# A change to a kernel

A Trainium2 kernel in Tile. Each change is traced through the code before it is run; then its result is given, and at the end why.

## The inputs

From the reference program:

~~~python
D_MODEL = 2048
BATCH = 1
SEQ = 512
DEPTH = 1
PLE_DIM = 256
RW_HEADS = 16
RW_HEAD_DIM = 64
RW_WIDTH = RW_HEADS * RW_HEAD_DIM
DECAY_LORA = 64
AAA_LORA = 64
FOX_HEADS = 16
FOX_HEAD_DIM = 64
FOX_WIDTH = FOX_HEADS * FOX_HEAD_DIM
Q_BLOCK = 128
NORM_EPS = 1e-6
GN_EPS = 64e-5
RW_COLS = 4 * RW_WIDTH + DECAY_LORA + AAA_LORA
FOX_COLS = 4 * FOX_WIDTH + FOX_HEADS
GATE_COLS = 2 * D_MODEL
N_IN = RW_COLS + FOX_COLS + GATE_COLS
kernel_name = 'hybrid_rwkv7_fox_gated_merge'
_first_inputs = setup_inputs
_narrow_inputs = setup_inputs
~~~

The reference program's inputs, by name, type and shape:

~~~text
x: float32 [1, 512, 2048]
p: float32 [1, 1, 512, 256]
norm_g: float32 [1, 2048]
w_in: float32 [1, 2048, 12432]
rw_shift_mu: float32 [1, 4224]
rw_w0: float32 [1, 1024]
rw_w_lora_up: float32 [1, 64, 1024]
rw_a0: float32 [1, 1024]
rw_a_lora_up: float32 [1, 64, 1024]
rw_k_k: float32 [1, 1024]
rw_k_a: float32 [1, 1024]
rw_r_k: float32 [1, 16, 64]
rw_ln_g: float32 [1, 1024]
rw_ln_b: float32 [1, 1024]
fox_b_f: float32 [1, 16]
w_up_rwkv: float32 [1, 1024, 2048]
w_up_fox: float32 [1, 1024, 2048]
w_out: float32 [1, 2048, 2048]
ple_proj: float32 [1, 256, 2048]
ple_gate_w: float32 [1, 2048, 2048]
ple_norm_g: float32 [1, 2048]
final_norm_g: float32 [2048]
~~~

## The kernel

This version passes the check below.

~~~python
import math
from contextlib import ExitStack
import numpy as np
import concourse.bass as bass
import concourse.tile as tile
from concourse import mybir
from concourse.masks import make_identity
F32 = mybir.dt.float32
F32R = mybir.dt.float32r
AF = mybir.ActivationFunctionType
ALU = mybir.AluOpType
AX = mybir.AxisListType
PSUM = bass.MemoryType.PSUM
DRAM = bass.MemoryType.DRAM
P = 128
T = 512
D = 2048
KT = D // P
NPAIR = 8
NC = 8
C0 = math.exp(-0.5)
NORM_EPS = 1e-6
GN_EPS = 64e-5
NEG = -3.0e38
LAST = 3
RW_ORDER = (("k", 1), ("v", 2), ("r", 0), ("g", 3))
FX_ORDER = (("k", 1), ("q", 0), ("v", 2), ("g", 3))
F2 = 10
B2 = 11
EARLY = 7
LAG = 1
PC_NG, PC_PNG, PC_FNG = 0, 16, 32
PC_MU = 48
PC_W0, PC_A0, PC_KK, PC_KA, PC_RK = 81, 89, 97, 105, 113
PC_LNG, PC_LNB = 121, 129
PC_BF = 137
PC_N = 138
LAT = 1.0
class Tensor:
    def __init__(self, eng):
        self.eng, self.t = eng, 0.0
    def matmul(self, out, lhsT, rhs, start, stop, skip=False):
        m, n = lhsT.free_size(), rhs.free_size()
        self.eng.matmul(out, lhsT, rhs, start=start, stop=stop, skip_group_check=skip)
        if rhs.dtype == F32R:
            self.t += max(m / 1.2, n / 2.4) + 3
        else:
            self.t += max(2 * m / 1.2, 4 * n / 2.4) + 6
    def transpose(self, out, in_, ident):
        self.eng.transpose(out, in_, ident)
        self.t += 110
class Streams:
    WAIT = "wait"
    def __init__(self, pe):
        self.pe, self.live = pe, []
    def spawn(self, gen):
        self.live.append([self.pe.t, gen])
    def drive(self, main):
        waiting = False
        while True:
            self.live.sort(key=lambda x: x[0])
            if self.live and (waiting or self.live[0][0] <= self.pe.t):
                one = self.live[0]
                self.pe.t = max(self.pe.t, one[0])
                try:
                    one[0] = self.pe.t + LAT * next(one[1])
                    one[0] = max(one[0], self.pe.t)
                except StopIteration:
                    self.live.remove(one)
                continue
            waiting = False
            try:
                waiting = next(main) == self.WAIT
            except StopIteration:
                break
        assert not self.live
def build(tc, a, out, dbg=None):
    nc = tc.nc
    ctx = ExitStack()
    dbg = dbg or {}
    v, s, g, dma = nc.vector, nc.scalar, nc.gpsimd, nc.sync
    keep = tc.keep_in_program_order
    pe = Tensor(nc.tensor)
    const = ctx.enter_context(tc.tile_pool(name="const", bufs=1))
    wp = ctx.enter_context(tc.tile_pool(name="wp", bufs=3))
    dr = ctx.enter_context(tc.tile_pool(name="dr", bufs=2, space=DRAM))
    act = ctx.enter_context(tc.tile_pool(name="act", bufs=32))
    psm = ctx.enter_context(tc.tile_pool(name="psm", bufs=2, space=PSUM))
    slabs = []
    AHEAD = 3
    made = [0]
    def plan(src, n, nk=KT, slab=8):
        ids = []
        for c in range(0, nk, slab):
            k = min(slab, nk - c)
            raw = [src[n, :, c * P : (c + k) * P], None]
            for j in range(0, k, 4):
                ids.append(len(slabs))
                slabs.append([raw, j, min(4, k - j), None])
        return ids
    def piece(i):
        while made[0] <= min(i + min(AHEAD, 1 + i), len(slabs) - 1):
            one = slabs[made[0]]
            raw, j, k, _ = one
            if raw[1] is None:
                w = raw[0].free_size()
                raw[1] = wp.tile([P, 1024], F32, tag="raw", bufs=2, name=f"raw{made[0]}")
                dma.dma_start(raw[1][:, :w], raw[0])
            w = k * P
            src = raw[1][:, j * P : j * P + w]
            if made[0] in w_pg[KT - 1]:
                hi, lo = (act.tile([P, 512], F32R, tag="b", name=f"{n}{made[0]}") for n in ("hi", "lo"))
            else:
                hi = wp.tile([P, 512], F32R, tag="hi", bufs=4, name=f"hi{made[0]}")
                lo = wp.tile([P, 512], F32R, tag="lo", bufs=4, name=f"lo{made[0]}")
            s.copy(hi[:, :w], src)
            v.tensor_tensor(lo[:, :w], src, hi[:, :w].bitcast(F32), op=ALU.subtract)
            one[3] = (hi, lo)
            made[0] += 1
        return slabs[i][3]
    def step(ps, w, x, start, stop):
        pe.matmul(ps, w[0], x[0], start=start, stop=False)
        pe.matmul(ps, w[0], x[1], start=False, stop=False)
        pe.matmul(ps, w[1], x[0], start=False, stop=stop)
    def product(ps, ids, xs, ts=slice(0, T)):
        n = len(xs)
        if ts != slice(0, T):
            xs = [(x[0][:, ts], x[1][:, ts]) for x in xs]
        for kt in range(n):
            hi, lo = piece(ids[kt // 4])
            k = slice((kt % 4) * P, (kt % 4 + 1) * P)
            step(ps, (hi[:, k], lo[:, k]), xs[kt], kt == 0, kt == n - 1)
            yield
    def psmain(name):
        return psm.tile([P, T], F32, tag="main", name=name)
    w_lora, w_rw, w_fx, w_gate, w_up, w_out, w_pp, w_pg = [], {}, {}, {}, {}, [], [], []
    def lay_plan():
        i0 = RW_ORDER[0][1]
        first, second = plan(a["w_lora"], 0, slab=4), plan(a["w_mix"], i0, slab=4)
        slabs[:] = [slabs[i] for pair in zip(first, second) for i in pair]
        w_lora.extend(range(0, 8, 2))
        w_rw[0, i0] = range(1, 8, 2)
        for p in range(NPAIR):
            for _, i in RW_ORDER:
                if (p, i) != (0, i0):
                    w_rw[p, i] = plan(a["w_mix"], 8 * p + i)
            for _, i in FX_ORDER:
                w_fx[p, i] = plan(a["w_mix"], 8 * p + 4 + i)
        for n in range(KT + EARLY + LAG):
            if n < KT:
                w_gate[0, n] = plan(a["w_gate"], n)
            if n >= EARLY + LAG:
                w_up[0, n - EARLY - LAG] = plan(a["w_up_rw"], n - EARLY - LAG, 8)
        for n in range(KT + 1):
            if n < KT:
                w_gate[1, n] = plan(a["w_gate"], KT + n)
            if n > 0:
                w_up[1, n - 1] = plan(a["w_up_fox"], n - 1, 8)
        for n in range(KT):
            w_out.append(plan(a["w_out"], n))
        for n in range(KT):
            if n % 4 == 0:
                w_pp.append(plan(a["w_pp"], n // 4, 8))
            if n < KT - LAST:
                w_pg.append(plan(a["w_pg"], n))
        for half in range(2):
            for n in range(KT - LAST, KT):
                w_pg.append(w_pg[KT - 1] if half == 1 and n == KT - 1 else plan(a["w_pg"], n))
    lay_plan()
    pc = const.tile([P, PC_N], F32, name="pc")
    nc.scalar.dma_start(pc, a["pc"])
    ident = const.tile([P, P], F32, name="ident")
    make_identity(nc, ident)
    ones = const.tile([P, P], F32, name="ones")
    g.memset(ones, 1.0)
    bones = const.tile([P, P], F32, name="bones")
    g.memset(bones, 0.0)
    g.memset(bones[0:64, 0:64], 1.0)
    g.memset(bones[64:128, 64:128], 1.0)
    bonesr = const.tile([P, P], F32R, name="bonesr")
    v.tensor_copy(bonesr, bones)
    incl = const.tile([P, P], F32, name="incl")
    g.affine_select(out=incl, in_=ones, pattern=[[1, P]], compare_op=ALU.is_ge, fill=0.0, base=0, channel_multiplier=-1)
    sm = const.tile([P, P], F32, name="sm")
    for h in range(2):
        hs = slice(64 * h, 64 * h + 64)
        g.affine_select(out=sm[hs, 0:64], in_=ones[hs, 0:64], pattern=[[1, 64]], compare_op=ALU.is_gt, fill=0.0, base=0, channel_multiplier=-1)
        g.affine_select(out=sm[hs, 64:128], in_=ones[hs, 0:64], pattern=[[1, 64]], compare_op=ALU.is_ge, fill=0.0, base=0, channel_multiplier=-1)
    rmask = const.tile([P, NC, 64], F32, name="rmask")
    g.memset(rmask, 1.0)
    g.memset(rmask[:, :, 0:1], 0.0)
    ninit = const.tile([P, 8, 32], F32, name="ninit")
    g.memset(ninit, 1.0)
    for q in range(4):
        qs = slice(32 * q, 32 * q + 32)
        g.affine_select(out=ninit[qs], in_=ninit[qs], pattern=[[-1, 8], [1, 32]], compare_op=ALU.is_equal, fill=0.0, base=-8 * q, channel_multiplier=0)
    stack = const.tile([P, 64], F32, name="stack")
    for h in range(2):
        v.tensor_copy(stack[64 * h : 64 * h + 64], ident[64 * h : 64 * h + 64, 64 * h : 64 * h + 64])
    mhalf = const.tile([P, NC], F32, name="mhalf")
    g.memset(mhalf, -0.5)
    omu = const.tile([P, 33], F32, name="omu")
    v.tensor_scalar(omu, pc[:, PC_MU : PC_MU + 33], -1.0, 1.0, op0=ALU.mult, op1=ALU.add)
    hwa = const.tile([P, 16], F32, name="hwa")
    v.tensor_scalar(hwa, pc[:, PC_W0 : PC_W0 + 16], 0.5, None, op0=ALU.mult)
    omka = const.tile([P, 8], F32, name="omka")
    v.tensor_scalar(omka, pc[:, PC_KA : PC_KA + 8], -1.0, 1.0, op0=ALU.mult, op1=ALU.add)
    def rsqrt_mean(pool, ps, dst):
        m = pool.tile([P, T], F32, tag="sq", bufs=2, name="rs_m")
        y2 = pool.tile([P, T], F32, tag="sq", bufs=2, name="rs_y2")
        v.tensor_scalar(m, ps, 1.0 / D, NORM_EPS, op0=ALU.mult, op1=ALU.add)
        s.activation(dst, m, AF.Ln)
        s.activation(dst, dst, AF.Exp, scale=-0.5)
        v.tensor_tensor(y2, dst, dst, op=ALU.mult)
        v.tensor_tensor(y2, y2, m, op=ALU.mult)
        v.tensor_scalar(y2, y2, -0.5, 1.5, op0=ALU.mult, op1=ALU.add)
        v.tensor_tensor(dst, dst, y2, op=ALU.mult)
    rb = const.tile([P, T], F32, name="rb")
    las = [const.tile([P, T], F32R, name=f"la{h}") for h in range(2)]
    cq = const.tile([P, 4, 16], F32, name="cq")
    cdr = dr.tile([16, T], F32, tag="cdr", bufs=1, name="cdr")
    ydr_rw = [dr.tile([P, T], F32, tag=f"yrw{p}", bufs=1, name=f"yrw{p}") for p in range(NPAIR)]
    ydr_fx = [dr.tile([P, T], F32, tag=f"yfx{p}", bufs=1, name=f"yfx{p}") for p in range(NPAIR)]
    sigp = ctx.enter_context(tc.tile_pool(name="sigp", bufs=2))
    mix = ExitStack()
    psx = mix.enter_context(tc.tile_pool(name="psx", bufs=1, space=PSUM))
    def shifted(pool, ps, mi, dst):
        zt = pool.tile([P, T + 1], F32, tag="zt", bufs=1, name=f"zt{mi}")
        g.memset(zt[:, 0:1], 0.0)
        v.tensor_tensor(zt[:, 1 : T + 1], ps, rb, op=ALU.mult)
        s.activation(dst, zt[:, 1 : T + 1], AF.Copy, scale=omu[:, mi : mi + 1])
        v.scalar_tensor_tensor(dst, zt[:, 0:T], pc[:, PC_MU + mi : PC_MU + mi + 1], dst, op0=ALU.mult, op1=ALU.add)
    xs = []
    small = {}
    def prelude():
        pre = ExitStack()
        xin = pre.enter_context(tc.tile_pool(name="xin", bufs=2))
        wf = xin.tile([P, 256], F32, bufs=1, name="wf")
        wfs = xin.tile([P, KT, 48], F32R, bufs=1, name="wfs")
        wf3 = wf.rearrange("p (k c) -> p k c", c=16)
        nc.scalar.dma_start(wf, a["w_fl"])
        g.memset(wfs[:, :, 16:32].bitcast(F32), 0.0)
        acc = xin.tile([P, T], F32, bufs=1, name="acc")
        ps_l, ps_r = psmain("lora"), psmain("rw0_0")
        ps_f = psx.tile([P, T], F32, tag="A", bufs=2, name="fl")
        xt0 = []
        def load(kt):
            xt = xin.tile([P, T], F32, tag="xt", bufs=8, name=f"x{kt}")
            dma.dma_start(xt, a["xT"][kt])
            xh = act.tile([P, T], F32R, tag="b", name=f"xh{kt}")
            xl = act.tile([P, T], F32R, tag="b", name=f"xl{kt}")
            gcol = pc[:, PC_NG + kt : PC_NG + kt + 1]
            s.activation(xh, xt, AF.Copy, scale=gcol)
            v.scalar_tensor_tensor(xl, xt, gcol, xh.bitcast(F32), op0=ALU.mult, op1=ALU.subtract)
            xs.append((xh, xl))
            if kt == 0:
                xt0.append(xt)
            else:
                sq = xin.tile([P, T], F32, tag="sq", bufs=2, name=f"sq{kt}")
                s.activation(sq, xt, AF.Square)
                g.tensor_tensor(acc, acc, sq, op=ALU.add)
        for kt in range(KT):
            while len(xs) <= min(kt + kt // 2, KT - 1):
                load(len(xs))
            if kt == 0:
                piece(0)
                s.copy(wfs[:, :, 0:16], wf3)
                v.tensor_tensor(wfs[:, :, 32:48], wf3, wfs[:, :, 0:16].bitcast(F32), op=ALU.subtract)
                s.activation(acc, xt0[0], AF.Square)
            if kt == 12:
                ps = psx.tile([P, T], F32, tag="A", bufs=2, name="ssq")
                pe.matmul(ps, ones, acc, start=True, stop=True)
                rsqrt_mean(xin, ps, rb)
            flags = (kt == 0, kt == KT - 1)
            k = slice((kt % 4) * P, (kt % 4 + 1) * P)
            for ids, ps in ((w_lora, ps_l), (w_rw[0, RW_ORDER[0][1]], ps_r)):
                hi, lo = piece(ids[kt // 4])
                step(ps, (hi[:, k], lo[:, k]), xs[kt], *flags)
            both = [(ps_f[0:48], wfs[:, kt], xs[kt][0]), (ps_f[0:16], wfs[:, kt, 0:16], xs[kt][1])]
            for i, one in enumerate(both if kt < KT - 1 else both[::-1]):
                pe.matmul(*one, start=(kt == 0 and i == 0), stop=(kt == KT - 1 and i == 1))
            yield
        la = xin.tile([P, T], F32, bufs=1, name="la")
        shifted(xin, ps_l, 32, la)
        s.activation(la[0:64], la[0:64], AF.Tanh)
        for h in range(2):
            hs, ho = slice(64 * h, 64 * h + 64), slice(64 - 64 * h, 128 - 64 * h)
            s.copy(las[h][hs], la[hs])
            v.tensor_tensor(las[h][ho], la[hs], las[h][hs].bitcast(F32), op=ALU.subtract)
        zf = sigp.tile([P, T], F32, tag="sg", bufs=2, name="zf")
        v.tensor_tensor(zf[0:16], ps_f[0:16], rb[0:16], op=ALU.mult)
        zl = sigp.tile([P, T], F32, tag="sg", bufs=2, name="zl")
        v.tensor_tensor(zl[0:16], ps_f[32:48], rb[32:48], op=ALU.mult)
        v.tensor_tensor(zf[0:16], zf[0:16], zl[0:16], op=ALU.add)
        v.tensor_scalar(zf[0:16], zf[0:16], pc[0:16, PC_BF : PC_BF + 1], None, op0=ALU.add)
        pre.close()
        small["zf"], small["ps_r"] = zf, ps_r
    def forget_gates():
        zf = small["zf"]
        yield 9400
        pt = psx.tile([P, 4, 16], F32, tag="A", bufs=2, name="zft")
        for i in range(4):
            pe.transpose(pt[:, i, :], zf[0:16, i * P : (i + 1) * P], ident[0:16, 0:16])
        fl = b2("fl")
        u, e, q, w, lf = (fl[:, 64 * n : 64 * n + 64].rearrange("p (i h) -> p i h", h=16) for n in range(5))
        v.tensor_copy(u, pt)
        s.activation(e, u, AF.Abs)
        s.activation(e, e, AF.Exp, scale=-1.0)
        v.tensor_scalar(q, e, 2.0, None, op0=ALU.add)
        v.reciprocal(q, q)
        v.tensor_tensor(e, e, q, op=ALU.mult)
        v.tensor_tensor(q, e, e, op=ALU.mult)
        g.memset(w, 2.0 / 19)
        for n in range(17, 0, -2):
            v.tensor_tensor(w, w, q, op=ALU.mult)
            v.tensor_scalar(w, w, 2.0 / n, None, op0=ALU.add)
        v.tensor_tensor(w, w, e, op=ALU.mult)
        v.scalar_tensor_tensor(lf, u, 0.0, w, op0=ALU.min, op1=ALU.subtract)
        yield 18000
        pcq = psx.tile([P, 4, 16], F32, tag="A", bufs=2, name="pcq")
        for i in range(4):
            for j in range(i + 1):
                pe.matmul(pcq[:, i, :], incl if j == i else ones, lf[:, j, :], start=(j == 0), stop=(j == i))
        v.tensor_copy(cq, pcq)
        yield 2400
        pcr = psx.tile([16, T], F32, tag="A", bufs=2, name="pcr")
        for i in range(4):
            pe.transpose(pcr[:, i * P : (i + 1) * P], cq[:, i, :], ident)
        cr = sigp.tile([P, T], F32, tag="sg", bufs=2, name="cr")
        v.tensor_copy(cr[0:16], pcr)
        dma.dma_start(cdr, cr[0:16])
    def b2(name):
        return big.tile([P, T], F32, tag="b2", bufs=B2, name=name)
    def b4(shape, name):
        return big.tile(shape, F32, tag="b4", bufs=7, name=name)
    def psa(shape, name):
        return psx.tile(shape, F32, tag="A", bufs=2, name=name)
    def c3(t):
        return t.rearrange("p (c t) -> p c t", t=64)
    def need(z, *names):
        while any(n not in z for n in names):
            yield 450
    def rw_mixer(p, z):
        col = lambda base: pc[:, base + p : base + p + 1]
        half = lambda h: slice(64 * h, 64 * h + 64)
        yield 6500 if p == 0 else 0
        sig, aa = b2(f"sig{p}"), b2(f"aa{p}")
        lur = big.tile([P, 256], F32, tag="lur", bufs=1, name=f"lur{p}")
        luh = big.tile([P, 256], F32R, tag="luh", bufs=1, name=f"luh{p}")
        dma.dma_start(lur, a["lup"][p])
        s.copy(luh, lur)
        lul = small["lul"]
        for h in range(2):
            cs = slice(P * h, P * h + P)
            v.tensor_tensor(lul[half(h), cs], lur[half(h), cs], luh[half(h), cs].bitcast(F32), op=ALU.subtract)
        yield 4700
        for h, (dst, hc) in enumerate(((sig, p), (aa, 8 + p))):
            cs = slice(P * h, P * h + P)
            ps = psa([P, T], f"lo{h}_{p}")
            pe.matmul(ps, luh[:, cs], las[h], start=True, stop=False)
            pe.matmul(ps, lul[:, cs], las[h], start=False, stop=True)
            s.activation(dst, ps, AF.Tanh, scale=0.5, bias=hwa[:, hc : hc + 1])
            v.tensor_scalar(dst, dst, 0.5, 0.5, op0=ALU.mult, op1=ALU.add)
        lcs = b2(f"lcs{p}")
        v.tensor_tensor_scan(lcs, rmask.rearrange("p c t -> p (c t)"), sig, 0.0, op0=ALU.mult, op1=ALU.add)
        pw = big.tile([P, NC, 65], F32, tag="pw", bufs=1, name=f"pw{p}")
        g.memset(pw[:, :, 0:1], 1.0)
        s.activation(pw[:, :, 1:65], c3(lcs), AF.Exp, scale=-C0)
        s.activation(lcs, lcs, AF.Exp, scale=C0)
        ip = lcs
        pcs = big.tile([P, 2, NC, 1], F32, tag="pcs", bufs=2, name=f"pcs{p}")[64:128]
        for h in range(2):
            v.tensor_copy(pcs[:, h], pw[half(h), :, 64:65])
        yield from need(z, "k")
        k = z["k"]
        kr, kr2, kp = b2(f"kr{p}"), b2(f"kr2{p}"), b2(f"kp{p}")
        s.activation(kr, k, AF.Copy, scale=col(PC_KK))
        s.activation(kr2, kr, AF.Square)
        ar = b4([P, 2, NC, 64], f"ar{p}")
        v.tensor_tensor(ar[:, 0], pw[:, :, 0:64], c3(kr), op=ALU.mult)
        v.tensor_tensor(kr, kr, aa, op=ALU.mult)
        v.tensor_tensor(kr, kr, ip, op=ALU.mult)
        s.activation(aa, aa, AF.Identity, scale=col(PC_KA), bias=omka[:, p : p + 1])
        v.tensor_tensor(k, k, aa, op=ALU.mult)
        v.tensor_tensor(kp, k, ip, op=ALU.mult)
        bdb, bdk = small["bd", 0], small["bd", 1]
        for h in range(2):
            s.copy(bdb[half(h), :, half(h)], c3(kr)[half(h)])
        for h in range(2):
            s.copy(bdk[half(h), :, half(h)], c3(kp)[half(h)])
        yield 9500 if p == 0 else 4500
        pn = psa([P, 4, 2], f"pn{p}")
        for j in range(4):
            pe.matmul(pn[:, j], kr2[:, j * P : (j + 1) * P], bones[:, 0:128:64], start=True, stop=True)
        n2 = big.tile([P, NC, 1], F32, tag="ns2", bufs=2, name=f"ns2{p}")
        n1 = n2.rearrange("p c o -> p (c o)")
        for h in range(2):
            for par in range(2):
                v.tensor_scalar(n1[half(h), par:NC:2], pn[half(par), :, h], 1e-24, -1.0, op0=ALU.max, op1=ALU.mult)
        v.reciprocal(n1, n1)
        ms, mi = b2(f"ms{p}"), b2(f"mi{p}")
        for dst, cs in ((ms, slice(0, 64)), (mi, slice(64, 128))):
            g.tensor_tensor(c3(dst), sm[:, cs].unsqueeze(1).to_broadcast([P, NC, 64]),
                            n2.to_broadcast([P, NC, 64]), op=ALU.mult)
        av, ba, ka = (b4([P, NC, P], f"{n}{p}") for n in ("av", "ba", "ka"))
        def token_major(name, pieces):
            ps = psa([P, 4, 2, 64], f"{name}{p}")
            for j in range(4):
                pe.transpose(ps[:, j], pieces(j), ident)
            return ps
        def by_heads(dst, ps):
            for h in range(2):
                for par in range(2):
                    s.copy(dst[half(h), par:NC:2], ps[half(par), :, h])
        by_heads(av[:, :, 0:64], token_major("at", lambda j: ar[:, 0, 2 * j : 2 * j + 2].rearrange("p c t -> p (c t)")))
        yield 5000 if p == 0 else 2000
        ps = token_major("bt", lambda j: kr[:, j * P : (j + 1) * P])
        for h in range(2):
            for par in range(2):
                v.tensor_tensor(ba[half(h), par:NC:2, 64:128], ps[half(par), :, h],
                                n2[half(h), par:NC:2].to_broadcast([64, 4, 64]), op=ALU.mult)
        yield 1400
        by_heads(ka[:, :, 64:128], token_major("kt", lambda j: kp[:, j * P : (j + 1) * P]))
        yield from need(z, "v")
        vv = z["v"]
        yield 3500
        vst = c3(b2(f"vst{p}"))
        by_heads(vst, token_major("vt", lambda j: vv[:, j * P : (j + 1) * P]))
        vbd = small["bd", 4]
        for h in range(2):
            s.copy(vbd[half(h), :, half(h)], vst[half(h)])
        yield from need(z, "r")
        r = z["r"]
        v.tensor_tensor(ar[:, 1], pw[:, :, 1:65], c3(r), op=ALU.mult)
        v.scalar_tensor_tensor(r, r, col(PC_RK), k, op0=ALU.mult, op1=ALU.mult)
        rh, rl = (big.tile([P, T], F32R, tag="b2", bufs=B2, name=f"rk{n}{p}") for n in "hl")
        s.copy(rh, r)
        v.tensor_tensor(rl, r, rh.bitcast(F32), op=ALU.subtract)
        yield 3500
        lt = c3(b2(f"lt{p}"))
        lak, mt = small["bd", 2], small["bd", 3]
        smb = lambda cs, n: sm[:, cs].unsqueeze(1).to_broadcast([P, 4, 64])[n]
        for q in range(2):
            cs = slice(4 * q, 4 * q + 4)
            ps = psa([P, 4, P], f"gb{p}_{q}")
            for j in range(4):
                pe.matmul(ps[:, j], bdb[:, 4 * q + j], ar[:, :, 4 * q + j], start=True, stop=True)
            v.tensor_tensor(lt[:, cs], ps[:, :, 0:64], c3(ms)[:, cs], op=ALU.mult)
            v.tensor_tensor(ba[:, cs, 0:64], ps[:, :, 64:128], c3(mi)[:, cs], op=ALU.mult)
            yield 900
        ldr = dr.tile([32, 32, 32], F32, tag="ldr", name=f"ldr{p}")
        mdr = dr.tile([32, 32, 32], F32, tag="mdr", name=f"mdr{p}")
        blocks = [(h, b, slice(64 * h + 32 * b, 64 * h + 32 * b + 32), 16 * b + 8 * h) for h in range(2) for b in range(2)]
        for h, b, bs, i in blocks:
            dma.dma_start(ldr[i : i + 8].rearrange("c i t -> i c t"), lt[bs, :, 32 * b : 32 * b + 32])
        lr = b4([P, 32, 32], f"lr{p}")
        dma.dma_start(lr, ldr.unsqueeze(0).to_broadcast([4, 32, 32, 32]).rearrange("g q i t -> g q (i t)"))
        for q in range(2):
            cs = slice(4 * q, 4 * q + 4)
            ps = psa([P, 4, P], f"gk{p}_{q}")
            for j in range(4):
                pe.matmul(ps[:, j], bdk[:, 4 * q + j], ar[:, :, 4 * q + j], start=True, stop=True)
            for h in range(2):
                v.tensor_tensor(lak[half(h), cs, half(h)], ps[half(h), :, 0:64],
                                smb(slice(0, 64), half(h)), op=ALU.mult)
            v.tensor_tensor(ka[:, cs, 0:64], ps[:, :, 64:128], smb(slice(64, 128), slice(0, P)), op=ALU.mult)
            yield 900
        ps = psa([P, T], f"bo{p}")
        pe.matmul(ps, bonesr, rh, start=True, stop=False)
        pe.matmul(ps, bonesr, rl, start=False, stop=True)
        bv = b2(f"bv{p}")
        v.tensor_tensor(bv, ps, vv, op=ALU.mult)
        yield 500
        ps = psa([P, NC, 64], f"rv{p}")
        for c in range(NC):
            pe.matmul(ps[:, c], lak[:, c], vst[:, c], start=True, stop=True)
        s.copy(av[:, :, 64:128], ps)
        yield from need(z, "g")
        sg = b2(f"sg{p}")
        s.activation(sg, z["g"], AF.Tanh, scale=0.5)
        v.scalar_tensor_tensor(sg, sg, 1.0, z["g"], op0=ALU.add, op1=ALU.mult)
        nn = big.tile([P, 8, 32], F32, tag="nn", bufs=1, name=f"nn{p}")
        tp = big.tile([P, 8, 32], F32, tag="tp", bufs=1, name=f"tp{p}")
        yield 4450
        keep(v.tensor_tensor(tp, ninit[:, :, 0:1].to_broadcast([P, 8, 32]), lr[:, 0:1, :].to_broadcast([P, 8, 32]), op=ALU.mult))
        v.tensor_tensor(nn, ninit, tp, op=ALU.add)
        for j in range(1, 31):
            if j % 4 == 3:
                yield 1750
            m = 31 - j
            v.tensor_tensor(tp[:, :, 0:m], nn[:, :, j : j + 1].to_broadcast([P, 8, m]),
                            lr[:, j : j + 1, j + 1 : 32].to_broadcast([P, 8, m]), op=ALU.mult)
            v.tensor_tensor(nn[:, :, j + 1 : 32], nn[:, :, j + 1 : 32], tp[:, :, 0:m], op=ALU.add)
        dma.dma_start(mdr.rearrange("q (g r) t -> g q (r t)", r=8), nn.rearrange("p r t -> p (r t)"))
        for h, b, bs, i in blocks:
            dma.dma_start(mt[bs, :, bs], mdr[i : i + 8].rearrange("c i t -> i c t"))
        x3 = big.tile([P, NC, 32], F32, tag="x3", bufs=1, name=f"x3{p}")
        lo, up = (lambda h: slice(64 * h, 64 * h + 32)), (lambda h: slice(64 * h + 32, 64 * h + 64))
        yield 11000
        for h in range(2):
            keep(v.transpose(x3[lo(h)], mt[lo(h), :, lo(h)]))
        yield 12500
        ps = psa([P, NC, 32], f"x3{p}")
        for c in range(NC):
            for h in range(2):
                pe.matmul(ps[up(h), c], lt[lo(h), c, 32:64], x3[lo(h), c], start=True, stop=True)
        for h in range(2):
            s.copy(x3[up(h)], ps[up(h)])
        yield 1700
        ps = psa([P, NC, 32], f"x4{p}")
        for c in range(NC):
            for h in range(2):
                pe.matmul(ps[lo(h), c], x3[up(h), c], mt[up(h), c, up(h)], start=True, stop=True)
        for h in range(2):
            v.tensor_copy(mt[lo(h), :, up(h)], ps[lo(h)])
        yield 2000
        bua, buv = bdb, bdk
        for q in range(2):
            cs = slice(4 * q, 4 * q + 4)
            ps = psa([P, 4, P], f"u{p}_{q}")
            for j in range(4):
                pe.matmul(ps[:, j], mt[:, 4 * q + j], av[:, 4 * q + j], start=True, stop=True)
            for dst, at in ((bua, slice(0, 64)), (buv, slice(64, 128))):
                for h in range(2):
                    s.copy(dst[half(h), cs, half(h)], ps[half(h), :, at])
            yield 2000
        tr = b4([P, NC, P], f"tr{p}")
        py = []
        for q in range(2):
            j0 = 1 - q
            cs = slice(4 * q + j0, 4 * q + 4)
            ps = psa([P, 4, P], f"tr{p}_{q}")
            for j in range(j0, 4):
                pe.matmul(ps[:, j], bua[:, 4 * q + j], ba[:, 4 * q + j], start=True, stop=True)
            v.tensor_tensor(tr[:, cs, 0:64], ps[:, j0:, 0:64], ar[:, 1, cs], op=ALU.add)
            v.tensor_tensor(tr[:, cs, 64:128], ps[:, j0:, 64:128],
                            stack.unsqueeze(1).to_broadcast([P, 4 - j0, 64]), op=ALU.add)
            yield 300
            one = psx.tile([P, 4, P], F32, tag="Y", bufs=2, name=f"py{p}_{q}")
            for j in range(4):
                c = 4 * q + j
                pe.matmul(one[:, j], ba[:, c], buv[:, c], start=j == 0, stop=False, skip=True)
                pe.matmul(one[:, j], ka[:, c], vbd[:, c], start=False, stop=c == 0, skip=True)
            py.append(one)
            yield 900
        for c in range(1, NC):
            st = small["st", c % 2]
            before = py[(c - 1) // 4][64:128, (c - 1) % 4]
            s.activation(st[0:64, 0:64], before[:, 0:64], AF.Copy, scale=pcs[:, 0, c - 1])
            v.tensor_scalar(st[64:128, 64:128], before[:, 64:128], pcs[:, 1, c - 1], None, op0=ALU.mult)
            yield 1600
            pe.matmul(py[c // 4][:, c % 4], tr[:, c], st, start=False, stop=True, skip=True)
            yield 300
        yc, sq = b2(f"yc{p}"), b2(f"ysq{p}")
        y4 = yc.rearrange("p (j d) -> p j d", d=P)
        for q in range(2):
            for par in range(2):
                s.copy(y4[half(par), 2 * q : 2 * q + 2], py[q][0:64, par:4:2])
        mean = big.tile([P, NC, 1], F32, tag="mean", bufs=1, name=f"mean{p}")
        var = big.tile([P, NC], F32, tag="var", bufs=1, name=f"var{p}")
        rst = big.tile([P, NC, 1], F32, tag="rst", bufs=1, name=f"rst{p}")
        nt = big.tile([P, NC], F32, tag="nt", bufs=1, name=f"nt{p}")
        m1 = mean.rearrange("p c o -> p (c o)")
        r1 = rst.rearrange("p c o -> p (c o)")
        v.tensor_reduce(m1, c3(yc), axis=AX.X, op=ALU.add)
        v.tensor_scalar(m1, m1, 1.0 / 64, None, op0=ALU.mult)
        v.tensor_tensor(c3(yc), c3(yc), mean.to_broadcast([P, NC, 64]), op=ALU.subtract)
        s.activation(sq, yc, AF.Square)
        v.tensor_reduce(var, c3(sq), axis=AX.X, op=ALU.add)
        v.tensor_scalar(var, var, 1.0 / 64, GN_EPS, op0=ALU.mult, op1=ALU.add)
        g.tensor_tensor(r1, var, mhalf, op=ALU.pow)
        v.tensor_tensor(nt, r1, r1, op=ALU.mult)
        v.tensor_tensor(nt, nt, var, op=ALU.mult)
        v.tensor_scalar(nt, nt, -0.5, 1.5, op0=ALU.mult, op1=ALU.add)
        v.tensor_tensor(r1, r1, nt, op=ALU.mult)
        v.tensor_tensor(c3(yc), c3(yc), rst.to_broadcast([P, NC, 64]), op=ALU.mult)
        yield 13000
        ps = psa([P, T], f"yt{p}")
        for j in range(4):
            pe.transpose(ps[:, j * P : (j + 1) * P], yc[:, j * P : (j + 1) * P], ident)
        yt = b2(f"yt{p}")
        s.activation(yt, ps, AF.Identity, scale=col(PC_LNG), bias=col(PC_LNB))
        v.tensor_tensor(yt, yt, bv, op=ALU.add)
        v.scalar_tensor_tensor(yt, yt, 0.5, sg, op0=ALU.mult, op1=ALU.mult)
        dma.dma_start(ydr_rw[p], yt)
    def f2(name, bufs=None):
        return big.tile([P, T], F32, tag="f2", bufs=F2, name=name)
    def psf(shape, name):
        return psx.tile(shape, F32, tag="F", bufs=1, name=name)
    def fox_mixer(p, z):
        vt = f2(f"fvt{p}").rearrange("p (j d) -> p j d", d=P)
        done = []
        def token_major():
            ps = psf([P, 4, P], f"fvt{p}")
            for j in range(4):
                pe.transpose(ps[:, j], z["v"][:, j * P : (j + 1) * P], ident)
            s.copy(vt, ps)
            done.append(1)
        yield from need(z, "k", "q")
        q, k = z["q"], z["k"]
        qs, ks = ([big.tile([P, T], F32R, tag="f2", bufs=F2, name=f"{n}{p}_{h}") for h in range(2)] for n in ("qs", "ks"))
        kl = [small["kl", h] for h in range(2)]
        for h in range(2):
            hs, ho = slice(64 * h, 64 * h + 64), slice(64 - 64 * h, 128 - 64 * h)
            s.copy(qs[h][hs], q[hs])
            v.tensor_tensor(qs[h][ho], q[hs], qs[h][hs].bitcast(F32), op=ALU.subtract)
            s.copy(ks[h][hs], k[hs])
            s.copy(ks[h][ho], k[hs])
            v.tensor_tensor(kl[h][hs], k[hs], ks[h][hs].bitcast(F32), op=ALU.subtract)
            yield 1400
        o = f2(f"fo{p}")
        blocks = [(h, i) for h in range(2) for i in range(4)]
        cb, dds, pos = {}, {}, {}
        def fetch(h):
            cb[h] = big.tile([P, T], F32, tag="cb", bufs=1, name=f"cb{2 * p + h}")
            dma.dma_start(cb[h], cdr[2 * p + h : 2 * p + h + 1, :].to_broadcast([P, T]))
        def decays(h, i):
            hd, n = 2 * p + h, (i + 1) * P
            dd = dds[h, i] = big.tile([P, T], F32, tag="dd", bufs=2, name=f"dd{hd}_{i}")
            g.tensor_scalar(dd[:, :n], cb[h][:, :n], -1.0, cq[:, i, hd : hd + 1], op0=ALU.mult, op1=ALU.add)
            g.affine_select(out=dd[:, n - P : n], in_=dd[:, n - P : n], pattern=[[-1, P]], compare_op=ALU.is_ge,
                            fill=NEG, base=0, channel_multiplier=1)
        def weights(h, i):
            hd, n, dd = 2 * p + h, (i + 1) * P, dds[h, i]
            nm = big.tile([P, 2], F32, tag="nm", bufs=4, name=f"nm{hd}_{i}")
            lg = psf([P, T], f"lg{hd}_{i}")
            pe.matmul(lg[:, :n], qs[h][:, i * P : n], ks[h][:, 0:n], start=True, stop=False)
            pe.matmul(lg[:, :n], qs[h][:, i * P : n], kl[h][:, 0:n], start=False, stop=True)
            v.tensor_tensor_reduce(dd[:, :n], lg[:, :n], dd[:, :n], -1.0, 3.4e38, op0=ALU.add, op1=ALU.min,
                                   accum_out=nm[:, 0:1])
            s.activation(dd[:, :n], dd[:, :n], AF.Exp, scale=-1.0, bias=nm[:, 0:1], accum_out=nm[:, 1:2])
            v.reciprocal(nm[:, 1:2], nm[:, 1:2])
            s.activation(dd[:, :n], dd[:, :n], AF.Copy, scale=nm[:, 1:2])
        fetch(0)
        yield 4000
        decays(0, 0)
        yield 1500
        weights(0, 0)
        for b, (h, i) in enumerate(blocks):
            hs, n = slice(64 * h, 64 * h + 64), (i + 1) * P
            if (h, i) == (0, 3):
                fetch(1)
                yield 4000
            if b < 7:
                decays(*blocks[b + 1])
                yield 1500
                weights(*blocks[b + 1])
            yield 2600 if b < 7 else 5500
            ps = psf([P, 4, P], f"pT{2 * p + h}_{i}")
            for j in range(i + 1):
                pe.transpose(ps[:, j], dds[h, i][:, j * P : (j + 1) * P], ident)
            pt = big.tile([P, 4, P], F32, tag="pt", bufs=2, name=f"pt{2 * p + h}_{i}")
            s.copy(pt[:, 0 : i + 1], ps[:, 0 : i + 1])
            yield 2600
            if not done:
                yield from need(z, "v")
                yield 700
                token_major()
                yield 1500
            if i == 0:
                pos[h] = psx.tile([P, T], F32, tag="O", bufs=1, name=f"po{p}_{h}")
            for j in range(i + 1):
                pe.matmul(pos[h][:, i * P : n], vt[:, j], pt[:, j], start=(j == 0), stop=(j == i))
            if i == 3:
                s.copy(o[hs], pos[h][hs])
        yield from need(z, "g")
        sg = f2(f"fsg{p}")
        s.activation(sg, z["g"], AF.Tanh)
        v.scalar_tensor_tensor(sg, sg, 1.0, z["g"], op0=ALU.add, op1=ALU.mult)
        y = f2(f"fy{p}")
        v.tensor_tensor(y, o, sg, op=ALU.mult)
        dma.dma_start(ydr_fx[p], y)
    def split(pool, src, name):
        hi = pool.tile([P, T], F32R, tag="b", name=f"{name}h")
        lo = pool.tile([P, T], F32R, tag="b", name=f"{name}l")
        s.copy(hi, src)
        v.tensor_tensor(lo, src, hi.bitcast(F32), op=ALU.subtract)
        return hi, lo
    def main():
        nonlocal big
        yield from prelude()
        big = mix.enter_context(tc.tile_pool(name="big", bufs=2))
        for i in range(5):
            t = small["bd", i] = big.tile([P, NC, P], F32, tag=f"bd{i}", bufs=1, name=f"bd{i}")
            g.memset(t, 0.0)
        for i in range(2):
            t = small["st", i] = big.tile([P, P], F32, tag=f"st{i}", bufs=1, name=f"st{i}")
            g.memset(t, 0.0)
            t = small["kl", i] = big.tile([P, T], F32R, tag=f"kl{i}", bufs=1, name=f"kl{i}")
            g.memset(t.bitcast(F32), 0.0)
        t = small["lul"] = big.tile([P, 256], F32R, tag="lul", bufs=1, name="lul")
        g.memset(t.bitcast(F32), 0.0)
        streams.spawn(forget_gates())
        for p in range(NPAIR):
            z = {}
            streams.spawn(rw_mixer(p, z))
            for name, i in RW_ORDER:
                if (p, i) == (0, RW_ORDER[0][1]):
                    ps = small["ps_r"]
                else:
                    ps = psmain(f"rw{p}_{name}")
                    yield from product(ps, w_rw[p, i], xs)
                zt = b2(f"z{name}{p}")
                shifted(big, ps, 8 * i + p, zt)
                z[name] = zt
            z = {}
            streams.spawn(fox_mixer(p, z))
            for name, i in FX_ORDER:
                ps = psmain(f"fx{p}_{name}")
                yield from product(ps, w_fx[p, i], xs)
                zt = f2(f"fz{name}{p}")
                if name in "qg":
                    v.scalar_tensor_tensor(zt, ps, 0.125 if name == "q" else 0.5, rb, op0=ALU.mult, op1=ALU.mult)
                else:
                    v.tensor_tensor(zt, ps, rb, op=ALU.mult)
                z[name] = zt
        def gate(half, n, pool, tag, bufs):
            ps = psmain(f"gate{half}_{n}")
            yield from product(ps, w_gate[half, n], xs)
            sg = pool.tile([P, T], F32, tag=tag, bufs=bufs, name=f"gsg{half}_{n}")
            v.tensor_tensor(sg, ps, rb, op=ALU.mult)
            s.activation(sg, sg, AF.Sigmoid)
            sgs[half, n] = sg
        sgs, sdr = {}, []
        for n in range(EARLY):
            yield from gate(0, n, sigp, "sg", 2)
            sdr.append(dr.tile([P, T], F32, tag=f"sdr{n}", bufs=1, name=f"sdr{n}"))
            dma.dma_start(sdr[n], sgs[0, n])
        yield Streams.WAIT
        mix.close()
        if "y_rw" in dbg:
            for p in range(NPAIR):
                dma.dma_start(dbg["y_rw"][p], ydr_rw[p])
                dma.dma_start(dbg["y_fox"][p], ydr_fx[p])
        late = ctx.enter_context(tc.tile_pool(name="late", bufs=39))
        pss = ctx.enter_context(tc.tile_pool(name="pss", bufs=2, space=PSUM))
        def branch(half, ydr):
            ys = []
            for p in range(NPAIR):
                yt = late.tile([P, T], F32, tag="yin", bufs=2, name=f"yin{half}_{p}")
                dma.dma_start(yt, ydr[p])
                ys.append(split(late, yt, f"y{half}_{p}"))
            return ys
        merged = []
        y0 = branch(0, ydr_rw)
        for n in range(EARLY, KT + EARLY + LAG):
            if n < KT:
                yield from gate(0, n, late, "b", 39)
            m = n - EARLY - LAG
            if m < 0:
                continue
            ps = psmain(f"up0_{m}")
            yield from product(ps, w_up[0, m], y0)
            if m < EARLY:
                sg = sigp.tile([P, T], F32, tag="sg", bufs=2, name=f"sgb{m}")
                dma.dma_start(sg, sdr[m])
            else:
                sg = sgs[0, m]
            mm = late.tile([P, T], F32, tag="b", name=f"m{m}")
            v.tensor_tensor(mm, ps, sg, op=ALU.mult)
            merged.append(mm)
        ms = []
        y1 = branch(1, ydr_fx)
        for n in range(KT + 1):
            if n < KT:
                yield from gate(1, n, sigp, "sg", 2)
            if n == 0:
                continue
            ps = psmain(f"up1_{n - 1}")
            yield from product(ps, w_up[1, n - 1], y1)
            sg = sgs[1, n - 1]
            v.tensor_tensor(sg, ps, sg, op=ALU.mult)
            v.tensor_tensor(merged[n - 1], merged[n - 1], sg, op=ALU.add)
        if "merged" in dbg:
            for n in range(KT):
                dma.dma_start(dbg["merged"][n], merged[n])
        for n in range(KT):
            ms.append(split(act, merged[n], f"mg{n}"))
        x2d = [dr.tile([P, T], F32, tag=f"x2d{n}", bufs=1, name=f"x2d{n}") for n in range(KT)]
        acc = late.tile([P, T], F32, tag="acc", bufs=1, name="acc2")
        xg, pin = [], []
        def square_sum(acc, x, n):
            if n == 0:
                s.activation(acc, x, AF.Square)
                return
            sq = late.tile([P, T], F32, tag="sq", bufs=2, name=f"sq_{n}")
            s.activation(sq, x, AF.Square)
            g.tensor_tensor(acc, acc, sq, op=ALU.add)
        for n in range(KT):
            ps = psmain(f"wo{n}")
            yield from product(ps, w_out[n], ms)
            xr = late.tile([P, T], F32, tag="yin", bufs=2, name=f"xr{n}")
            dma.dma_start(xr, a["xT"][n])
            x2 = late.tile([P, T], F32, tag="b", name=f"x2_{n}")
            v.tensor_tensor(x2, ps, xr, op=ALU.add)
            gcol = pc[:, PC_PNG + n : PC_PNG + n + 1]
            hi = late.tile([P, T], F32R, tag="b", name=f"x2h{n}")
            lo = late.tile([P, T], F32R, tag="b", name=f"x2l{n}")
            s.activation(hi, x2, AF.Copy, scale=gcol)
            v.scalar_tensor_tensor(lo, x2, gcol, hi.bitcast(F32), op0=ALU.mult, op1=ALU.subtract)
            xg.append((hi, lo))
            square_sum(acc, x2, n)
            dma.dma_start(x2d[n], x2)
            if n == KT - 4:
                for i in range(2):
                    pr = late.tile([P, T], F32, tag="yin", bufs=2, name=f"pin{i}")
                    dma.dma_start(pr, a["pT"][i])
                    pin.append(split(late, pr, f"pin{i}"))
        def embedding(n):
            pp = pss.tile([P, T], F32, tag="s", bufs=5, name=f"pp{n}")
            hi, lo = piece(w_pp[n // 4][n % 4 // 2])
            for i in range(2):
                c = slice((n % 2 * 2 + i) * P, (n % 2 * 2 + i + 1) * P)
                step(pp, (hi[:, c], lo[:, c]), pin[i], i == 0, i == 1)
            return pp
        root = late.tile([P, 3, 4], F32, tag="root", bufs=1, name="root")
        rb2 = late.tile([P, T], F32, tag="rbx", bufs=1, name="rb2")
        acc3 = late.tile([P, T], F32, tag="acc", bufs=1, name="acc3")
        accs = [acc3[:, 0:256], acc3[:, 256:512]]
        x3s, pps = [], []
        for n in range(KT):
            x3s.append(act.tile([P, T], F32, tag="b", name=f"x3_{n}"))
            dma.dma_start(x3s[n], x2d[n])
        def square_half(h, x, n):
            sq = accs[h]
            if n > 0:
                sq = late.tile([P, 256], F32, tag="sq3", bufs=3, name=f"sq3_{n}_{h}")
            s.activation(sq, x, AF.Square)
            if 0 < n < KT - 1:
                g.tensor_tensor(accs[h], accs[h], sq, op=ALU.add)
            return sq
        def ple(n, ids, ts):
            w = ts.stop - ts.start
            ps = psmain(f"pg{n}_{ts.start}")
            yield from product(ps[:, :w], ids, xg, ts)
            if n == KT - 1:
                part_sum(ts.start // 256)
            if n == 0:
                pq = pss.tile([P, T], F32, tag="q", bufs=1, name="ssq2")
                pe.matmul(pq, ones, acc, start=True, stop=True)
                rsqrt_mean(late, pq, rb2)
            sg = sigp.tile([P, T], F32, tag="sg", bufs=2, name=f"psg{n}_{ts.start}")
            x = x3s[n][:, ts]
            v.tensor_tensor(sg[:, :w], ps[:, :w], rb2[:, ts], op=ALU.mult)
            s.activation(sg[:, :w], sg[:, :w], AF.Sigmoid)
            v.tensor_tensor(sg[:, :w], pps[n][:, ts], sg[:, :w], op=ALU.mult)
            v.tensor_tensor(x, x, sg[:, :w], op=ALU.add)
            for h in range(2):
                if ts.start <= 256 * h < ts.stop:
                    small["sq", h] = square_half(h, x3s[n][:, 256 * h : 256 * h + 256], n)
            s.activation(x, x, AF.Copy, scale=pc[:, PC_FNG + n : PC_FNG + n + 1])
        def part_sum(h):
            pq = pss.tile([P, 2], F32, tag="q", bufs=1, name=f"ssq4{h}")
            for i in range(2):
                pe.matmul(pq[:, i : i + 1], accs[h][:, i * P : (i + 1) * P], ones[:, 0:1], start=True, stop=True)
            v.tensor_scalar(root[:, 0, 2 * h : 2 * h + 2], pq, 1.0 / D, NORM_EPS, op0=ALU.mult, op1=ALU.add)
        def final(h):
            m, r, w = (root[:, i, 2 * h : 2 * h + 2] for i in range(3))
            pq = pss.tile([P, 2], F32, tag="q", bufs=1, name=f"ssq3{h}")
            for i in range(2):
                pe.matmul(pq[:, i : i + 1], small["sq", h][:, i * P : (i + 1) * P], ones[:, 0:1], start=True, stop=True)
            v.scalar_tensor_tensor(m, pq, 1.0 / D, m, op0=ALU.mult, op1=ALU.add)
            g.tensor_tensor(r, m, mhalf[:, 0:2], op=ALU.pow)
            v.tensor_tensor(w, r, r, op=ALU.mult)
            v.scalar_tensor_tensor(w, w, -0.5, m, op0=ALU.mult, op1=ALU.mult)
            v.scalar_tensor_tensor(r, w, 1.5, r, op0=ALU.add, op1=ALU.mult)
            dg = late.tile([P, 2, P], F32, tag="dg", bufs=1, name=f"dg{h}")
            v.tensor_scalar(dg[:, 0], ident, r[:, 0:1], None, op0=ALU.mult)
            s.activation(dg[:, 1], ident, AF.Copy, scale=r[:, 1:2])
            yield 5000
            pb = pss.tile([P, 2, P], F32, tag="q", bufs=1, name=f"pb{h}")
            for i in range(2):
                pe.matmul(pb[:, i], ones, dg[:, i], start=True, stop=True)
            rb3 = late.tile([P, T], F32, tag="yin", bufs=2, name=f"rb3{h}")[:, 0:256]
            pb = pb.rearrange("p i t -> p (i t)")
            s.copy(rb3, pb)
            for n in range(0, KT, 2):
                both = act.tile([P, 2, 256], F32, tag="b", name=f"out{n}_{h}")
                for i in range(2):
                    x = x3s[n + i][:, 256 * h : 256 * h + 256]
                    if n % 4 == 2 and i == 1:
                        g.tensor_tensor(both[:, i], x, rb3, op=ALU.mult)
                    else:
                        v.tensor_tensor(both[:, i], x, pb, op=ALU.mult)
                (nc.scalar if h == 1 and n % 4 else dma).dma_start(
                    out[n : n + 2, :, 256 * h : 256 * h + 256].rearrange("n p t -> p n t"), both)
                if h == 0:
                    yield 400
        def last_norm(h):
            yield 3400 if h == 0 else 0
            yield from final(h)
        for n in range(KT - LAST):
            if n % 4 == 0:
                pps += [embedding(n + i) for i in range(4)]
            yield from ple(n, w_pg[n], slice(0, T))
        if len(pps) < KT:
            pps += [embedding(KT - 4 + i) for i in range(4)]
        for h in range(2):
            for i in range(LAST):
                yield from ple(KT - LAST + i, w_pg[KT - LAST + h * LAST + i], slice(256 * h, 256 * h + 256))
            streams.spawn(last_norm(h))
        yield Streams.WAIT
    big = None
    streams = Streams(pe)
    with tc.manual_schedule(engines={mybir.EngineType.PE}):
        streams.drive(main())
    ctx.close()
def _tiles(w):
    k, n = w.shape
    return np.ascontiguousarray(w.reshape(k // P, P, n // P, P).transpose(2, 1, 0, 3)).reshape(n // P, P, k)
def _cols(x):
    return np.asarray(x).reshape(-1, P).T
def layout(i):
    f = {k: np.asarray(x) for k, x in i.items()}
    w = f["w_in"][0]
    rw, fx, gt = w[:, :4224], w[:, 4224:8336], w[:, 8336:]
    mix = []
    for p in range(NPAIR):
        mix += [rw[:, j * 1024 + p * P : j * 1024 + (p + 1) * P] for j in range(4)]
        mix += [fx[:, j * 1024 + p * P : j * 1024 + (p + 1) * P] for j in range(4)]
    pc = np.zeros((P, PC_N), np.float32)
    def put(c, x):
        x = _cols(x)
        pc[:, c : c + x.shape[1]] = x
    put(PC_NG, f["norm_g"][0])
    put(PC_PNG, f["ple_norm_g"][0])
    put(PC_FNG, f["final_norm_g"])
    put(PC_MU, f["rw_shift_mu"][0])
    for c, n in ((PC_W0, "rw_w0"), (PC_A0, "rw_a0"), (PC_KK, "rw_k_k"), (PC_KA, "rw_k_a"), (PC_RK, "rw_r_k"),
                 (PC_LNG, "rw_ln_g"), (PC_LNB, "rw_ln_b")):
        put(c, f[n][0].reshape(-1))
    pc[0:16, PC_BF] = f["fox_b_f"][0]
    return {
        "xT": np.ascontiguousarray(f["x"][0].T).reshape(KT, P, T),
        "pT": np.ascontiguousarray(f["p"][0, 0].T).reshape(2, P, T),
        "pc": pc,
        "lup": np.stack([np.tile(f[n][0].reshape(64, NPAIR, P).transpose(1, 0, 2), (1, 2, 1))
                         for n in ("rw_w_lora_up", "rw_a_lora_up")], 2).reshape(NPAIR, P, 2 * P),
        "w_lora": _tiles(rw[:, 4096:]),
        "w_fl": np.ascontiguousarray(fx[:, 4096:].reshape(KT, P, 16).transpose(1, 0, 2)).reshape(P, KT * 16),
        "w_mix": _tiles(np.concatenate(mix, 1)),
        "w_gate": _tiles(gt),
        "w_up_rw": _tiles(f["w_up_rwkv"][0]),
        "w_up_fox": _tiles(f["w_up_fox"][0]),
        "w_out": _tiles(f["w_out"][0]),
        "w_pg": _tiles(f["ple_gate_w"][0]),
        "w_pp": _tiles(f["ple_proj"][0]).reshape(4, 4, P, 2 * P).transpose(0, 2, 1, 3).reshape(4, P, 8 * P),
    }
def kernel(**inputs):
    import concourse.bacc as bacc
    from concourse.bass_utils import run_bass_kernel_spmd
    nc = bacc.Bacc("TRN2", target_bir_lowering=False, num_devices=1, dynamic_dma_scratch_size=1024)
    arrays, aps = {}, {}
    for name, x in layout(inputs).items():
        x = np.ascontiguousarray(x)
        arrays[f"in_{name}"] = x
        aps[name] = nc.dram_tensor(f"in_{name}", x.shape, mybir.dt.from_np(x.dtype), kind="ExternalInput").ap()
    out = nc.dram_tensor("out_T", (KT, P, T), F32, kind="ExternalOutput").ap()
    with tile.TileContext(nc) as tc:
        build(tc, aps, out)
    r = run_bass_kernel_spmd(nc, [arrays], core_ids=[0])
    got = r.results[0]["out_T"]
    return np.ascontiguousarray(got.reshape(D, T).T).reshape(1, T, D)
~~~

## The check

Each version is built for the chip and then run in the instruction-level simulator with its race detector on. The run must end, and the outputs must be finite and agree with the reference within bounds. A version can fail by a data race, a semaphore race, a deadlock, NaN or inf, wrong values, a read of memory that it has not written, or a refusal by the build. The simulator fills memory that was never written with NaN and refuses most reads of bytes that still belong to an earlier tile. Tile gives a tile its slot at its first write; tiles of one tag take their slots in the order in which the code first writes them, while other ready work may be reordered; a deadlock over slots is found when the kernel is built. The race detector takes semaphore waits and drains, with what follows from them, as order. Queue order serves between TensorE's matmuls and transposes, except in the row-tile case below; on another engine it does not order a compute instruction's write after an earlier compute instruction's read, whatever the distance. It also counts as data races, when nothing orders them, two engines on one PSUM bank and 32-partition quadrant, reads included; two matmuls from different row tiles of one tiling mode into one bank and quadrant; and two Pool instructions in which different Q7 cores both read or both write the same 16 partitions, the cores being counted from each operand's start partition. A wait on an engine's compute instruction covers its earlier compute instructions. Most reads of SBUF or PSUM bytes last written under another tensor's name are refused, padding included.

## Change 1, to the kernel above

~~~diff
--- before.py
+++ after.py
@@ -36,6 +36,7 @@
 PC_BF = 137
 PC_N = 138
 LAT = 1.0
+NEAR = 1200
 class Tensor:
     def __init__(self, eng):
         self.eng, self.t = eng, 0.0
@@ -55,11 +56,16 @@
         self.pe, self.live = pe, []
     def spawn(self, gen):
         self.live.append([self.pe.t, gen])
+    def due(self):
+        t = self.pe.t
+        if self.live[0][0] > t:
+            return False
+        return t >= self.live[0][0] + NEAR or not any(t < one[0] <= t + NEAR for one in self.live[1:])
     def drive(self, main):
         waiting = False
         while True:
             self.live.sort(key=lambda x: x[0])
-            if self.live and (waiting or self.live[0][0] <= self.pe.t):
+            if self.live and (waiting or self.due()):
                 one = self.live[0]
                 self.pe.t = max(self.pe.t, one[0])
                 try:
@@ -384,6 +390,8 @@
         v.tensor_tensor(k, k, aa, op=ALU.mult)
         v.tensor_tensor(kp, k, ip, op=ALU.mult)
         bdb, bdk = small["bd", 0], small["bd", 1]
+        while p > 0 and ("py", p - 1) not in small:
+            yield 450
         for h in range(2):
             s.copy(bdb[half(h), :, half(h)], c3(kr)[half(h)])
         for h in range(2):
@@ -543,6 +551,7 @@
                 pe.matmul(one[:, j], ka[:, c], vbd[:, c], start=False, stop=c == 0, skip=True)
             py.append(one)
             yield 900
+        small["py", p] = True
         for c in range(1, NC):
             st = small["st", c % 2]
             before = py[(c - 1) // 4][64:128, (c - 1) % 4]
~~~

### Trace

1. The diff, hunk by hunk.
 - `NEAR = 1200` is a new Python constant; it touches no buffer.
 - `due()` replaces `self.live[0][0] <= self.pe.t` in `drive`. It alters when streams emit their instructions, hence the TensorE program order and the first-write order of tags `b2`, `b4`, `f2`, `A`, `Y`, `F`, `O`.
 - `rw_mixer` polls `("py", p - 1) not in small` before its copies into `bdb` and `bdk` (`bd0`, `bd1`).
 - `small["py", p] = True` follows the two `py` blocks. No operand, shape or bank is new.

2. `due()` termination. With `live[0]` at 1000 and another stream at 1500, t = 1000 defers; main adds about 648 per three-matmul `step` (3 × 216), and at t = 1648 the other stream is no longer above t, so `live[0]` runs. The worst case ends at `live[0][0] + NEAR` plus one step, near 1.85 µs late. When main yields WAIT, `due()` is bypassed. `self.live[0]` on an empty list cannot occur, because `self.live and` precedes it.

3. Can the poll spin for ever? For p = 0 it is skipped. For p = 1 the key `("py", 0)` is set by a stream spawned earlier, whose own `need` names come from main's z tiles. During polling main keeps advancing, since each `yield 450` returns control once t is below the stream's time. A poller always lies within `NEAR`, yet once t passes it, it stops counting. Mixer 7's flag is set and never awaited. No cycle of generators exists.

4. Does the emitted order keep `bd0` and `bd1` right? Mixer p-1 writes them as `bua, buv = bdb, bdk` in its `u` blocks, and reads them in `bua[:, 4 * q + j]` and `buv[:, c]`, the last in `py` q = 1. The flag comes after that. Mixer p's copies are therefore emitted after every reader, and Tile orders the write after the reads. Zero off-diagonal blocks are untouched by both users.

5. Other persistent buffers of the mixer. `vbd` is written by p after the poll, while its last reader at p-1 is `py`. `lak` and `mt` at p-1 are last read in `rv` and `u`, also before the flag. `st0`/`st1` are used after the flag, but p needs its recursion and yields of about 50 µs before its own chain, against 13 µs for p-1. `lul` is written by p before the poll; its p-1 readers are the `lo` matmuls, emitted long before.

6. Tag `b4`, 7 slots. `ar` of p precedes the poll. Live then at p-1: `ar, av, ba, ka, lr`, with `tr` appearing only after `lr` is dead. That makes 6 in all. After the flag only `tr` remains, and p adds `av, ba, ka, lr`: 6.

7. Tag `b2`, 11 slots, the tight one. During polling: `kr, kr2, kp`, `zk`, `zv`, perhaps `zr`, against p-1's `lt, bv, sg`: 9. After the flag p-1 holds `bv, sg, yc`, plus briefly `ysq` or `yt`: 4. Mixer p before the r step holds `kr, kp, zk, zv, ms, mi, zr`: 7, total 11. At `lt` it holds `zv, ms, mi, vst, rh, rl, lt`: 7, again 11 inside the `yt` block. Could `zg` make 12? It is produced around 15 µs after `zr`, whereas `lt` and both `gb` blocks come about 5 µs after it, freeing `ms` and `mi`. It fits, without spare.

8. The fox stream has no guard on `kl0`/`kl1`. A pair takes roughly 83 µs of main products plus about 24 µs of stream work. Fox p+1 writes `kl` about 128 µs after fox p's phase starts. Fox p's last `kl` read, `weights(1, 3)`, needs 21 + 56 µs plus some 26 deferrals; at 1 µs each, about 103 µs, and at the 1.85 bound about 125. The order holds, narrowly only at the bound. `f2` overlap is small then.

9. Forget gates: the stream needs about 30 µs to write `cq` and `cdr`, and fox 0 fetches after about 65 µs. Deferral of three yields does not invert them.

10. PSUM banks: main 2, A 2, Y 2, F 1, O 1, still 8. Two streams run back to back share `A`, but each block fills and empties its tile before yielding, so only stalls follow. The Trainium skill states that matmuls start and complete in program order.

11. Weighing: the riskiest new access is the early `s.copy(bdb[half(h), :, half(h)], ...)`, closed by the `("py", p - 1)` poll. Residual risk is a slot cycle in `b2` or a `kl` inversion from drifted timing; neither is reached by the counts. A pass is the forecast.

Verdict before the run: it passes the check (chance of passing: 77 in 100).

### Result

The version passed the check.

## Why change 1 passed

A near version produced NaN or inf:

~~~text
NonfiniteError: dt.float32@yc3_5475_set:[[512, 128], [1, 512]]_acted has 445 nonfinite elements, 0.67901611328125%
~~~

From that version to this one:

~~~diff
--- before.py
+++ after.py
@@ -391,4 +391,6 @@
         v.tensor_tensor(kp, k, ip, op=ALU.mult)
         bdb, bdk = small["bd", 0], small["bd", 1]
+        while p > 0 and ("py", p - 1) not in small:
+            yield 450
         for h in range(2):
             s.copy(bdb[half(h), :, half(h)], c3(kr)[half(h)])
@@ -550,4 +552,5 @@
             py.append(one)
             yield 900
+        small["py", p] = True
         for c in range(1, NC):
             st = small["st", c % 2]
~~~

`bd0` and `bd1` are single persistent tiles with two uses: `s.copy(bdb[half(h), :, half(h)], c3(kr)[half(h)])` early in mixer p, and `bua, buv = bdb, bdk` late in mixer p-1. Tile orders accesses as they are emitted, so it cannot repair a stream emitted too early: the values go wrong with no race.

This version holds because `while p > 0 and ("py", p - 1) not in small` keeps mixer p's copies out until mixer p-1 runs its own `small["py", p] = True`, after it has emitted the last matmuls that read `bua` and `buv`. That follows from the code.

The near version differs only in lacking these two pieces, and it gave nonfinite elements in the `_acted` result of `yc3`. The poll does nothing unless a mixer reaches it before the flag is set, so in the near version some mixer's copies into `bd0` and `bd1` were emitted too early. For `yc3` these were likely mixer 4's before mixer 3's `tr` or `py` matmuls, or mixer 3's before mixer 2's `u` copies. The message does not name the pair. The kernel before change 1 had the same unguarded copies; emission timing alone protected it, and `due()` shifts that timing.

On a chip. No chip run of this version is shown, and a pass in the simulator leaves that open.

The trace in hindsight. Step 4 decided it, with step 3 showing that the poll ends; step 11 names the same access and line.

Step 5 is false in one number: "yields of about 50 µs". From the flag to its own chain, mixer p yields 69.3 µs, 12.25 of it in the seven recursion pauses; the 13.3 µs of mixer p-1 stays well inside.

Step 7's "around 15 µs after `zr`" is a guess, and its "about 5 µs after it" holds only if mixer p is already waiting for `zr`; if `zr` came during the poll, as step 7 allows, 14.9 µs of yields lie between the poll's end and the first `gb` block. Step 8's "about 24 µs of stream work" is low: by the costs in `Tensor`, the two mixers of a pair add about 29 µs, which puts the next `kl` write later. Step 8's 56 µs and 26 yields recount correctly, and the stream's own TensorE time does not come on top of them, since `one[0] = self.pe.t + LAT * next(one[1])` reads `self.pe.t` before the generator runs. The pass settles the `kl` and `b2` doubts for this schedule only.

To carry over. When a change shifts how generator streams interleave, check every persistent tile that successive streams reuse for two purposes, and find the explicit flag that keeps the next stream's write behind the previous stream's last read in emission order.
